# A change to a kernel

A Trainium2 kernel in raw Bass. Each change is traced through the code before it is run; then its result is given, and at the end why.

## The inputs

From the reference program:

~~~python
D_MODEL = 1024
BATCH = 1
SEQ = 512
DEPTH = 1
DEC_BATCH = 8
DEC_SEQ = 1
PAST_LEN = 4096
PAGE_SIZE = 128
SB_HEADS = 8
SB_HEAD_DIM = 64
SB_WIDTH = SB_HEADS * SB_HEAD_DIM
SB_BLOCK = 128
SB_BIAS_HI = -2.0
SB_BIAS_LO = -10.0
GLA_HEADS = 4
GLA_DK = 64
GLA_DV = 128
GLA_KW = GLA_HEADS * GLA_DK
GLA_VW = GLA_HEADS * GLA_DV
GLA_GATE_RANK = 16
GLA_GATE_TAU = 16.0
GLA_CHUNK = 64
PEER_HEADS = 8
PEER_N_KEYS = 128
PEER_N_EXPERTS = PEER_N_KEYS * PEER_N_KEYS
PEER_TOPK = 16
PEER_QDIM = 256
PEER_HALF = PEER_QDIM // 2
PEER_BLOCK = 256
PLE_DIM = 256
RMS_EPS = 1e-6
_IN_SIZES = (SB_WIDTH, SB_WIDTH, SB_WIDTH,
             GLA_KW, GLA_KW, GLA_VW, GLA_VW,
             GLA_GATE_RANK,
             D_MODEL, D_MODEL)
IN_COLS = sum(_IN_SIZES)
_IN_SPLITS = tuple(int(s) for s in np.cumsum(_IN_SIZES)[:-1])
kernel_name = 'hybrid_stickbreak_gla_peer_step'
~~~

The reference program's inputs, by name, type and shape:

~~~text
x_prompt: float32 [1, 512, 1024]
x_sample: float32 [8, 1, 1024]
p_prompt: float32 [1, 1, 512, 256]
p_sample: float32 [1, 8, 1, 256]
cache_k: float32 [1, 320, 128, 8, 64]
cache_v: float32 [1, 320, 128, 8, 64]
state_gla: float32 [1, 8, 4, 64, 128]
page_table: int32 [8, 32]
norm1_g: float32 [1, 1024]
w_in: float32 [1, 1024, 5136]
b_gate: float32 [1, 2, 1024]
qa_norm_g: float32 [1, 64]
ka_norm_g: float32 [1, 64]
sb_bias: float32 [1, 8]
w_alpha: float32 [1, 16, 256]
b_alpha: float32 [1, 256]
ob_norm_g: float32 [1, 128]
w_up_a: float32 [1, 512, 1024]
w_up_b: float32 [1, 512, 1024]
w_o: float32 [1, 1024, 1024]
norm2_g: float32 [1, 1024]
w_peer_q: float32 [1, 1024, 2048]
peer_sub_keys: float32 [1, 8, 2, 128, 128]
expert_u: float32 [1, 16384, 1024]
expert_v: float32 [1, 16384, 1024]
norm3_g: float32 [1, 1024]
w_ple: float32 [1, 256, 1024]
w_ple_gate: float32 [1, 1024, 1024]
~~~

## The kernel

This version passes the check below. Parts that the changes do not touch are left out, as marked.

~~~python
from contextlib import ExitStack
import numpy as np
import concourse.bass as bass
from concourse import mybir
F32 = mybir.dt.float32
U32 = mybir.dt.uint32
I32 = mybir.dt.int32
ALU = mybir.AluOpType
ACT = mybir.ActivationFunctionType
AX = mybir.AxisListType
P = 128
D = 1024
KD = D // P
SEQ = 512
NB = 8
T = SEQ + NB
HALF = T // 2
HALVES = ((0, HALF), (HALF, T))
NT = SEQ // P
ROWS = [P] * NT + [NB]
PASS_COLS = ((0, 2 * P), (2 * P, T))
PASS_TILES = ((0, 1), (2, 3, NT))
H = 8
HD = 64
# ... lines 25 to 27 left out
NCH = SEQ // CHUNK
RANK = 16
TAU = 16.0
PAGES = 32
PAGE_ROW = H * HD
# ... lines 33 to 52 left out
V_AFTER = {2: 2, 3: 3, 5: 4, 6: 5, 7: 6}
KEYS_BANK = (6, 1, 1, 1)
Z_BANKS = ((2, 3, 4), (5, 6, 7))
Y_BANK = 1
Z_PARTS = (((0, 0),), ((1, 0), (3, 384)), ((2, 0),))
Z_AT = {0: 0, 1: 512, 3: 896, 2: 1024}
Z_COLS = 1280
BEHIND_AT = {0: 512, 1: 768}
# ... lines 61 to 66 stand in the diff
EARLY_KEYS = (2, 3, 3, 13)
GATE_KEYS = (4, 4, 4, 4, 4, 4, 2, 0)
V_IN_GATES = {4: ((4, 0), (4, 1)), 5: ((4, 2), (4, 3)), 6: ((4, 4), (4, 5)), 7: ((4, 6), (4, 7))}
V_IN_WO = {0: ((5, 0),), 1: ((5, 1), (5, 2)), 2: ((5, 3), (5, 4)), 3: ((5, 5), (5, 6)), 4: ((5, 7),),
           5: ((6, 0), (6, 1)), 6: ((6, 2), (6, 3)), 7: ((6, 4), (6, 5))}
V_IN_PQ = {0: (6, 6), 1: (7, 0), 2: (7, 2), 3: (7, 4), 4: (7, 6)}
FOLD_WO = {2: 4, 6: 5}
FOLD_PQ = {3: 6, 5: 7}
FIRST_QUERIES, FIRST_LISTS = 10, 7
QUERIES_AT = ({-1: 9, 0: 10, 1: 11, 3: 12, 4: 13, 5: 14, 6: 15},
              {g: j for j, g in enumerate((49, 50, 51, 52, 55, 56, 57, 58, 61, 62, 63, 64, 67, 68, 69, 70))})
# ... lines 78 to 95 left out
S_QA, S_KA, S_QB, S_KB, S_VA, S_VB, S_RB, S_GA, S_GB = 0, 4, 8, 10, 12, 16, 20, 24, 32
S_UP, S_WO, S_PQ, S_END = 40, 48, 56, 72
FRONT = (*range(S_QA, S_KA), *range(S_QB, S_VA), *range(S_VB, S_RB), *range(S_VA, S_VB), *range(S_KA, S_QB), *range(S_RB, S_GA))
# ... lines 99 to 119 left out
def _consts():
    i, j = np.arange(P)[:, None], np.arange(P)[None, :]
    pieces = [
        ("ident", i == j),
        ("mean_head", (i // HD == j // HD) / float(HD)),
# ... lines 125 to 139 left out
        ("chunk_reset", np.broadcast_to(np.arange(SEQ) % CHUNK != 0, (P, SEQ))),
# ... lines 141 to 146 left out
N_CONST = _consts().shape[1] - SEQ
V_G1, V_QG, V_KG, V_BA, V_BG, V_OG, N_VEC = 0, 8, 9, 10, 12, 28, 29
class Steps:
    def __init__(self, eng, own):
        self.eng, self.own, self.count, self.last = eng, own, {}, None
    def also(self, op, *args, signal=None, **kw):
        sem = signal if signal is not None else self.own
        key = sem.name
        self.count[key] = self.count.get(key, 0) + 1
        op(*args, **kw).then_inc(sem, 1)
        self.last = (sem, self.count[key])
# ... lines 158 to 160 left out
    def then(self, op, *args, signal=None, **kw):
        self.settle()
        self.also(op, *args, signal=signal, **kw)
# ... lines 164 to 169 left out
def build(nc, A):
    with ExitStack() as ctx:
        COLS = 53200
        arena = ctx.enter_context(nc.sbuf_tensor("arena", [P, COLS], F32))
        bank = [ctx.enter_context(nc.psum_tensor(f"bank{i}", [P, 512], F32))[:, :] for i in range(8)]
# ... lines 175 to 178 left out
        kept, at = lay(0, [("consts", N_CONST), ("vecs", 32), ("wring", RING_W * 1024)])
        zone1 = at
        first, end1 = lay(zone1, [
            ("qk", 8 * T), ("qkb", 4 * T), ("vab", 5 * 1024), ("cum", 2 * SEQ), ("qt", 2 * SEQ), ("kt", 2 * SEQ),
            ("qe", 2 * SEQ), ("states", 2 * (NCH + 1) * GDV), ("ob_tmp", 3 * T)])
# ... lines 184 to 191 left out
        front2, zone3 = lay(zone2, [("xn", 8 * T), ("srb", 4 * T)])
        back2, end2 = lay(zone2, [("h1B", 3 * D), ("xn2B", 3 * D)])
        assert end2 <= zone3
        front3, zone4 = lay(zone3, [("kdr", 2 * SEQ), ("ob", 4 * T)])
        assert zone4 - zone3 >= max(8 * (2 * P + NB), 2 * D + 2 * T)
        front4, end4 = lay(zone4, [
            ("xT", 8 * T), ("zs", 2048), ("part", 1024), ("kring", RING_K * PAGE_ROW),
            ("vring", RING_V * PAGE_ROW), ("la", 2 * T), ("abT", T), ("pt", NB * PAGES), ("abw", KD * HP // 2), ("alw", 256),
# ... lines 200 to 215 left out
        vecs = view("vecs")
        ident = cst("ident")
        wring = view("wring").rearrange("p (s c) -> p s c", s=RING_W)
        qk = view("qk").rearrange("p (m t) -> p m t", m=8)
# ... lines 220 to 227 left out
        xs_pad = states[:, 4].rearrange("p m e -> p (m e)").rearrange("p (k c) -> p k c", k=KD)
# ... lines 229 to 232 left out
        la_tmp = view("ob_tmp")[:, 0:2 * T]
        tmp = arena[:, tmp_at:end1]
        assert tmp_at >= maps["kt"][0]
        xn = view("xn").rearrange("p (m t) -> p m t", m=8)
        srb = view("srb").rearrange("p (m t) -> p m t", m=4)
        chunk_reset = arena[:, zone3:zone3 + SEQ]
        kdr = view("kdr").rearrange("p (t m c) -> p t m c", t=NT, m=2)
        kd = view("ob")[:, 0:2 * SEQ].rearrange("p (m t) -> p m t", m=2)
        ob = view("ob").rearrange("p (m t) -> p m t", m=4)
        yaT = arena[:, zone3:zone3 + 4 * T].rearrange("p (m t) -> p m t", m=4)
        xT = view("xT").rearrange("p (m t) -> p m t", m=8)
        qbc = view("xT")[:, 0:NB * PAGE_ROW].rearrange("p (b c) -> p b c", b=NB)
# ... lines 245 to 248 left out
        qa_sq = view("vring")[:, 0:2 * T].rearrange("p (u t) -> p u t", u=2)
        qa_std = view("vring")[:, 2 * T:6 * T].rearrange("p (u t) -> p u t", u=4)
# ... lines 251 to 262 left out
        mean_column, eps_column = gsmall[:, 32:33], gsmall[:, 33:34]
# ... lines 264 to 311 left out
        pT = arena[:, zone3 + 2 * D:zone3 + 2 * D + 2 * T].rearrange("p (m t) -> p m t", m=2)
# ... lines 313 to 346 left out
        for j in range(4):
            tile_items(S_QA + j, "qk", j)
# ... lines 349 to 361 left out
        for j in range(4, 8):
            tile_items(S_QA + j, "qk", j)
# ... lines 364 to 372 left out
        consts_landed, reset_landed, table_landed = sem("consts_landed"), sem("reset_landed"), sem("table_landed")
        vecs_landed, sq_dve = sem("vecs_landed"), sem("sq_dve")
        wab_landed, state_landed = sem("wab_landed"), sem("state_landed")
        sq_ready, mean1, std1, xn_ready = sem("sq_ready"), sem("mean1"), sem("std1"), sem("xn_ready")
        proj_ready, proj_taken, kstep = sem("proj_ready"), sem("proj_taken"), sem("kstep")
        qksq, qkmean, qkstd, qk_done = sem("qksq"), sem("qkmean"), sem("qkstd"), sem("qk_done")
        qb_ready, qb_taken, qb_landed, front_set = (sem(n) for n in ("qb_ready", "qb_taken", "qb_landed", "front_set"))
# ... lines 380 to 419 left out
        def slot_free(n):
            if n < FRONT_USES:
                s = FRONT[n]
                if s in ends:
                    return proj_ready, ends[s]
# ... lines 425 to 436 left out
        def page_numbers(engine, first, count):
            return nc.values_load_multi_w_load_instructions(
                page_table[0:1, first:first + count], engines=[engine], min_val=0, max_val=A["cache_k"].shape[0] - 1,
                skip_runtime_bounds_check_because="the entries of the page table are pages of the cache")[1]
        def item_bank(i):
            return bank[i % 6] if i < LATE_ITEM else bank[4 + i % 2]
# ... lines 443 to 450 left out
        def _(sp):
            def stream(a, b):
                for n in range(a, b):
                    if n >= RING_W:
                        sp.wait_ge(*slot_free(n - RING_W))
                    sp.dma_start(wring[:, n % RING_W], A["w_stream"][stream_tile(n)]).then_inc(w_in_slot[n % RING_W], 16)
            for k in range(4):
# ... lines 458 to 464 stand in the diff
            sp.wait_ge(front_set, 4)
            sp.dma_start(abw[:, :, 0:RANK], A["w_ab"]).then_inc(wab_landed, 16)
            for g in range(4):
                sp.dma_start(alw[32 * g:32 * g + RANK], A["w_alpha"]).then_inc(wab_landed, 16)
            sp.dma_start(bias_row, A["sb_bias"].partition_broadcast(P)).then_inc(wab_landed, 16)
            sp.wait_ge(xn_ready, KD + 2)
# ... lines 471 to 476 stand in the diff
            stream(8, 16)
            sp.wait_ge(table_landed, 16)
            read_numbers = {}
            def early_pages(first, end):
                for n in range(first, end):
                    if n % RING_V == 0:
                        read_numbers[n // RING_V] = page_numbers(mybir.EngineType.SP, n, RING_V)
# ... lines 484 to 487 left out
            stream(16, 21)
            sp.wait_ge(proj_taken, LATE_ITEM)
            sp.wait_ge(vs_taken, 2)
            sp.dma_start(A["new_v"][0:SEQ].rearrange("(t p) c -> p t c", p=P), vab[:, 0:NT, 0:512]).then_inc(out_done, 16)
            sp.dma_start(A["new_v"][SEQ:T], vab[0:NB, NT, 0:512]).then_inc(out_done, 16)
            sp.wait_ge(sc_ready, 4)
            sp.dma_start(sstate, A["state"]).then_inc(state_landed, 16)
            stream(21, 22)
            early_pages(RING_V, RING_V + HALF_V)
            stream(22, 23)
            early_pages(RING_V + HALF_V, 2 * RING_V)
            stream(23, FRONT_USES)
# ... lines 500 to 502 left out
            stream(FRONT_USES, FRONT_USES + 1)
            early_pages(3 * RING_V, 4 * RING_V)
            stream(FRONT_USES + 1, FRONT_USES + 2)
            early_pages(4 * RING_V, 5 * RING_V)
            stream(FRONT_USES + 2, FRONT_USES + RING_W)
            sp.wait_ge(qk_done, 8)
            sp.dma_start(A["new_kT"].rearrange("(m p) t -> p m t", p=P), qk[:, 4:8]).then_inc(out_done, 16)
# ... lines 510 to 515 left out
            for m in range(8):
                stream(gate_use(0, m, 0) + RING_W, gate_use(0, m, 0) + 2 * RING_W)
# ... lines 518 to 524 left out
            stream(wo_use(0, 3), pq_use(0, 3))
# ... lines 526 to 546 left out
            stream(pq_use(0, 3), pq_use(0, 8))
            other_first_lists()
            stream(pq_use(0, 8), pq_use(0, 11))
            other_lists(0, 0)
            stream(pq_use(0, 11), pq_use(0, 15))
            other_lists(0, 1)
            stream(pq_use(0, 15), gate_use(1, 0, 0))
            other_lists(0, 2)
            stream(gate_use(1, 0, 0), gate_use(1, 2, 0))
            other_lists(0, 3)
            stream(gate_use(1, 2, 0), gate_use(1, 3, 0))
            other_lists(1, 0)
            stream(gate_use(1, 3, 0), gate_use(1, 5, 0))
            other_lists(1, 1)
            stream(gate_use(1, 5, 0), gate_use(1, 7, 0))
            other_lists(1, 2)
            stream(gate_use(1, 7, 0), wo_use(1, RING_W))
            sp.dma_start(h1B[:, 0:2], A["x_rows"][2 * P:SEQ].rearrange("(t p) c -> p t c", p=P)).then_inc(rows_landed, 16)
            sp.dma_start(h1B[0:NB, 2], A["x_rows"][SEQ:T]).then_inc(rows_landed, 16)
            other_lists(1, 3)
            stream(wo_use(1, RING_W), pq_use(1, RING_W))
# ... lines 568 to 576 left out
            for j in range(16):
                if j + RING_W < 16:
                    stream(pq_use(1, j + RING_W), pq_use(1, j + RING_W + 1))
# ... lines 580 to 593 left out
            for n, (a, b) in enumerate(((0, 4), (4, 6), (6, 8))):
# ... lines 595 to 631 left out
            for q in range(4):
                sp.dma_start(A["y"][SEQ:T, chunk(q)], h1_quarters[group(q)]).then_inc(out_done, 16)
            sp.wait_ge(out_done, 16 * 14)
        @block.gpsimd
        def _(pool):
            c = Steps(pool, pool_steps)
            pool.memset(mean_column, 1.0 / D).then_inc(front_set, 1)
            pool.memset(eps_column, EPS).then_inc(front_set, 1)
            pool.memset(view("abw"), 0.0).then_inc(front_set, 1)
            pool.memset(alw, 0.0).then_inc(front_set, 1)
            pool.memset(xs_pad, 0.0).then_inc(front_set, 1)
# ... lines 643 to 695 left out
                            rows = (expert_sw[:, t % 2] if s % 2 else expert[:, t])[:, first_slot(t, i) + s:first_slot(t, i) + s + 1]
                        pool.indirect_dma_start(gring[:, s, :], None, A["experts"],
                                                bass.IndirectOffsetOnAxis(ap=rows, axis=0)).then_inc(g_landed[s], 16)
        @block.scalar
        def _(act):
            c = Steps(act, act_steps)
            A_ = nc.scalar.activation
# ... lines 703 to 708 stand in the diff
                c.also(A_, out, mean, ACT.Ln, bias=eps_column)
                c.then(A_, out, out, ACT.Exp, scale=-0.5, signal=signal)
            logs_and_exps()
            for half, (a, b) in enumerate(HALVES):
                act.wait_ge(mean1, half + 1)
                inverse_root(view("zs")[:, a:b], bank[6 + half][:, 0:HALF], std1)
            act.wait_ge(consts_landed, 16)
            def take(i):
                kind, j, half = items[i]
                act.wait_ge(proj_ready, i + 1)
                a, b = HALVES[half]
                src = item_bank(i)[:, 0:HALF]
                if kind == "qk":
                    c.also(A_, qk[:, j, a:b], src, ACT.Copy, signal=proj_taken)
                elif kind == "ab":
                    c.also(A_, abT[:, a:b], src, ACT.Copy, signal=proj_taken)
                elif kind == "qkb":
                    c.also(A_, qkb[:, j, a:b], src, ACT.Copy, scale=(GDK ** -0.5 if j < 2 else 1.0), signal=proj_taken)
                elif kind == "alpha":
                    c.also(A_, la[:, j, a:b], src, ACT.Identity, bias=vecs[:, V_BA + j:V_BA + j + 1], signal=proj_taken)
                elif kind in ("va", "vb"):
                    o = 0 if kind == "va" else 512
                    out = vab[:, j, o:o + 512] if j < NT else vs_sums[kind == "va"]
                    c.also(A_, out, item_bank(i), ACT.Copy, signal=proj_taken)
                else:
                    a, b = PASS_COLS[0]
                    c.also(A_, srb[:, j, a:b], item_bank(i)[:, 0:b - a], ACT.Silu, signal=proj_taken)
            def take_sample_rows(n):
                act.wait_ge(vs_ready, n + 1)
                o = (512, 0)[n]
                c.also(A_, vab[0:NB, NT, o:o + 512], bank[6 + n][0:NB, :], ACT.Copy, signal=vs_taken)
# ... lines 740 to 743 left out
            def squares(j):
                if j in (2, 3):
                    act.wait_ge(qkmean, 2 * (j - 1))
                elif j == 7:
                    act.wait_ge(qk_done, 5)
                for half, (a, b) in enumerate(HALVES):
                    if half == 0:
                        c.settle()
                    c.also(A_, norm_buffers(j)[0][:, a:b], qk[:, j, a:b], ACT.Square, signal=qksq)
            def roots(j):
                for half, (a, b) in enumerate(HALVES):
                    act.wait_ge(qkmean, 2 * j + half + 1)
                    inverse_root(norm_buffers(j)[1][:, a:b], bank[6 + half][:, 0:HALF], qkstd)
            def key_root(j, half):
                a, b = HALVES[half]
                act.wait_ge(qkmean, 2 * j + half + 1)
                inverse_root(norm_buffers(j)[1][:, a:b], bank[6][:, 0:HALF], qkstd)
            def take_tile(i):
                take(i)
                take(i + 1)
            def sample_query_roots():
                act.wait_ge(qb_ready, 2)
                c.also(A_, q_gain, bank[5][:, P:2 * P], ACT.Copy)
                for u in range(2):
# ... lines 768 to 780 stand in the diff
            roots(3)
            take(10)
            take(11)
            take_tile(AB_ITEM)
            for i in range(AB_ITEM + 2, VB_ITEM):
                take(i)
            act.wait_ge(la_in, 1)
            c.then(A_, la_tmp, la_tmp, ACT.Exp, scale=-1.0)
            c.then(A_, la_tmp, la_tmp, ACT.Ln, bias=1.0, signal=gla_e)
            for t in range(2):
                take(VB_ITEM + t)
            flat = lambda x: x.rearrange("p m t -> p (m t)")
            act.wait_ge(la_in, 2)
            c.also(A_, flat(qt), flat(kt), ACT.Exp, scale=1.0 / TAU, signal=gla_e)
            c.then(A_, flat(kt), flat(kt), ACT.Exp, scale=-1.0 / TAU, signal=gla_e)
            c.also(A_, flat(kd), flat(kd), ACT.Exp, scale=1.0 / TAU, signal=gla_e)
            c.also(A_, flat(qe), flat(cum), ACT.Exp, scale=1.0 / TAU, signal=gla_e)
            c.also(A_, sample_decay, la[:, :, SEQ:T], ACT.Exp, scale=1.0 / TAU, signal=gla_e)
            for i in range(VB_ITEM + 2, VB_ITEM + 5):
                take(i)
            take_sample_rows(0)
            for i in range(VB_ITEM + 5, LATE_ITEM):
                take(i)
            def two_samples(q):
                return zs[:, 512 * q:512 * q + 512]
            def sample_logs(q):
                act.wait_ge(zb_ready, q + 1)
                c.then(A_, part_l, part_l, ACT.Exp, scale=-1.0)
# ... lines 809 to 812 left out
            def take_v(b):
                act.wait_ge(v_done, b + 1)
                if V_NEXT[b]:
                    c.also(A_, v_cols[:, :, b], bank[V_BANK[b]][:, 0:4], ACT.Copy)
                    c.then(A_, bank[V_BANK[b]][:, :], cst("zero").to_broadcast([P, 512]), ACT.Copy, signal=v_taken)
                else:
                    c.also(A_, v_cols[:, :, b], bank[V_BANK[b]][:, 0:4], ACT.Copy, signal=v_taken)
            def take_rows(u):
                for par in range(2):
# ... lines 822 to 824 left out
                    c.also(A_, dst, src, ACT.Copy, signal=o_taken)
            late = lambda n: take(LATE_ITEM + n)
            for m in range(2):
                act.wait_ge(kd_tr, m + 1)
                c.also(A_, kdr[:, :, m, :], bank[m].rearrange("p (t c) -> p t c", t=NT), ACT.Copy, signal=kd_rows)
# ... lines 830 to 832 left out
            squares(4)
# ... lines 834 to 836 left out
            squares(5)
# ... lines 838 to 843 left out
            squares(6)
# ... lines 845 to 849 left out
            squares(7)
# ... lines 851 to 858 left out
            for par in range(2):
                act.wait_ge(so_ready, par + 1)
                src = bank[par][:, 0:16].rearrange("p (m b) -> p m b", m=2)
                dst = ob[:, :, SEQ:T].rearrange("p (m par) b -> p par m b", par=2)[:, par]
                c.also(A_, dst, src, ACT.Copy, signal=o_taken)
# ... lines 864 to 869 left out
            def ob_root(h):
                for half, (a, b) in enumerate(HALVES):
                    act.wait_ge(ob_mean, 2 * h + half + 1)
                    inverse_root(ob_tmp[:, h % 3, a:b], bank[4 + half][:, 0:HALF], ob_std)
# ... lines 874 to 894 left out
            def head_logs(h):
                _, soft = head_area(h)
                c.then(A_, soft, soft, ACT.Exp, scale=-1.0)
# ... lines 898 to 911 left out
            for h in range(H):
# ... lines 913 to 919 left out
                if h % 2 == 1:
                    act.wait_ge(y_ready, h // 2 + 1)
                    c.also(A_, yaT[:, h // 2, 0:SEQ], bank[Y_BANK][:, :], ACT.Copy, signal=y_taken)
                if h + 2 < H:
                    head_logs(h + 2)
            def gate_sigmoid(p, m, u):
# ... lines 926 to 933 left out
                c.also(A_, gtmp[:, m % 2, u, 0:b - a], bank[4 + u][:, 0:b - a], ACT.Sigmoid, bias=vecs[:, V_BG + j:V_BG + j + 1], signal=gate_taken)
# ... lines 935 to 940 left out
            def second_root(t):
# ... lines 942 to 946 left out
                c.then(A_, ssq[0:R, 5 + t:6 + t], ssq[0:R, t:t + 1], ACT.Sqrt, bias=cst("eps")[0:R], scale=1.0 / D, signal=h_std)
            def x2_columns(t):
# ... lines 949 to 951 left out
                if t < NT:
                    for k2 in range(2):
                        act.wait_ge(x2t_ready, 2 * t + k2 + 1)
                        c.also(A_, xn2T[p][:, 4 * k2:4 * k2 + 4, col:col + P],
                               bank[4 + 2 * (t % 2) + k2].rearrange("p (k c) -> p k c", k=4), ACT.Copy, signal=x2t_taken)
                else:
                    act.wait_ge(x2t_ready, 2 * NT + 1)
                    c.also(A_, xn2T[p][:, :, col:col + NB], bank[4][:, 0:64].rearrange("p (k c) -> p k c", k=8), ACT.Copy, signal=x2t_taken)
            def take_queries(p, j):
# ... lines 961 to 966 left out
                c.also(A_, qp[:, j % 2, 0:b - a], bank[4 + j % 2][:, 0:b - a], ACT.Copy, signal=pq_taken)
            def take_scores(p, j):
# ... lines 969 to 975 left out
                last = A_(s_ring[:, j % RING_S, 0:2 * P], bank[6 + j % 2][:, 0:2 * P], ACT.Copy)
                if p == 1:
                    last = A_(s_ring[0:NB, j % RING_S, 2 * P:3 * P], bank[6 + j % 2][0:NB, 2 * P:3 * P], ACT.Copy)
# ... lines 979 to 1004 left out
            for j in range(FIRST_QUERIES):
                if j in FOLD_PQ:
                    take_v(FOLD_PQ[j])
                if j == 5:
                    c.settle()
                    c.also(A_, yaT[:, :, SEQ:T], v_cols, ACT.Copy, signal=y_taken)
# ... lines 1011 to 1017 left out
            def h2_root(t):
# ... lines 1019 to 1023 left out
                c.then(A_, ssq[0:R, 5 + t:6 + t], ssq[0:R, t:t + 1], ACT.Sqrt, bias=cst("eps")[0:R], scale=1.0 / D, signal=h3_std)
            def x3_half(t, c2):
# ... lines 1026 to 1028 left out
                c.also(A_, columns[:, 4 * c2:4 * c2 + 4, 0:R],
                       bank[banks[c2]][:, 0:4 * R].rearrange("p (k c) -> p k c", k=4), ACT.Copy, signal=x3t_taken)
# ... lines 1031 to 1033 left out
            def ple_sigmoid_half(t, c2):
# ... lines 1035 to 1039 left out
                c.also(A_, rows[0:R, 512 * c2:512 * c2 + 512], bank[banks[c2]][0:R, :], ACT.Sigmoid, scale=rstd2[0:R, 5 + t:6 + t], signal=ple_sig)
# ... lines 1041 to 1070 left out
            def embeddings(g):
                for t, at in enumerate(EMBED_AT):
# ... lines 1073 to 1078 left out
            def slot_weights(t, i, g):
# ... lines 1080 to 1085 left out
                for s in (2 * g, 2 * g + 1):
                    slot = first_slot(t, i) + s
                    weight = sgate[:, s:s + 1] if samples else (gate_sw[:, t % 2] if s % 2 else gate[:, t])[:, slot:slot + 1]
                    last = A_(coef[:, s:s + 1], weight, ACT.Copy, scale=act_g[:, s:s + 1])
# ... lines 1090 to 1092 left out
                for s in (2 * g, 2 * g + 1):
                    rows, mask = (diag[:, s, 0:NB], cst("sample_of")) if samples else (diag[:, s], cst("ident64"))
                    last = A_(rows, mask, ACT.Copy, scale=coef[:, s:s + 1])
# ... lines 1096 to 1116 left out
            c.then(A_, last_std, last_sum, ACT.Sqrt, bias=cst("eps"), scale=1.0 / D, signal=h3_std)
# ... lines 1118 to 1126 left out
            c.also(A_, x3_quarters, bank[6][:, QUARTER:2 * QUARTER], ACT.Copy, signal=x3t_taken)
            act.wait_ge(token_sum, 1)
            c.also(A_, ssq[:, 5 + NT:6 + NT], bank[3][:, 0:1], ACT.Sqrt, bias=cst("eps"), scale=1.0 / D, signal=h3_std)
            ple_sigmoid_half(NT - 1, 1)
            act.wait_ge(xn3_ready, 2 * NT + 3)
            act.wait_ge(ple_ready, 4 * NT + 2)
            c.then(A_, sig_quarters, bank[7][:, 0:QUARTER], ACT.Sigmoid, scale=rstd2[:, 5 + NT:6 + NT], signal=ple_sig)
        @block.vector
        def _(dve):
            c = Steps(dve, dve_steps)
            V = nc.vector
            def absolute(out, x):
# ... lines 1139 to 1160 stand in the diff
                std = qa_std[:, j] if j < 4 else ob_tmp[:, (j - 4) % 3]
                c.then(V.scalar_tensor_tensor, out=qk[:, j], in0=qk[:, j], scalar=vecs[:, gain:gain + 1], in1=std,
                       op0=ALU.mult, op1=ALU.mult, signal=qk_done)
            z4 = zs.rearrange("p (b h g) -> p b g h", b=NB, h=H)
            key_steps = [0]
            def multiply_keys(n):
                i, b = n % K_QUADS, n // (PAGES // QUAD)
                dve.wait_ge(k_landed[i], 16 * QUAD * (n // K_QUADS + 1))
                four = kring[:, QUAD * i:QUAD * i + QUAD]
                V.tensor_tensor(four, four, qbc[:, b:b + 1, :].to_broadcast([P, QUAD, PAGE_ROW]), ALU.mult).then_inc(k_mul, 1)
            def sum_heads(n):
                i, b, first = n % K_QUADS, n // (PAGES // QUAD), PAGES - QUAD - QUAD * (n % (PAGES // QUAD))
                dve.wait_ge(k_mul, n + 1)
                V.tensor_reduce(z4[:, b:b + 1, first:first + QUAD, :].rearrange("p a c h -> p (a c) h"),
                                kring[:, QUAD * i:QUAD * i + QUAD].rearrange("p u (h d) -> p u h d", d=HD), AX.X, ALU.add).then_inc(k_sum, 1)
# ... lines 1176 to 1184 left out
            def scores_bias(q):
# ... lines 1186 to 1189 left out
                brow = bias_row.rearrange("p (b h g) -> p b h g", b=1, g=1).to_broadcast([P, 2, H, PAGES])
                c.also(V.tensor_tensor, zb3, zb3, brow, ALU.add)
                c.then(absolute, part_l, two_samples(q), signal=zb_ready)
            def scores_softplus(q):
                dve.wait_ge(dec_l, q + 1)
                c.also(V.scalar_tensor_tensor, out=part_l, in0=two_samples(q), scalar=0.0, in1=part_l, op0=ALU.max, op1=ALU.add)
                c.then(V.tensor_tensor_scan, part_sum, cst("page_reset"), part_l, 0.0, ALU.mult, ALU.add, signal=dec_sp)
            def scores_argument(q):
                dve.wait_ge(dec_z, q + 1)
                c.also(V.tensor_tensor, two_samples(q), two_samples(q), bank[KEYS_BANK[q]][:, :], ALU.add, signal=dec_arg)
            def own_heads(b):
# ... lines 1201 to 1206 left out
                own = cst("own_head").rearrange("p (h o) -> p h o", o=1).to_broadcast([P, H, HD])
                by_head = lambda x: x.rearrange("p (h d) -> p h d", d=HD)
                c.also(V.tensor_tensor, by_head(v_own[b % 2]), by_head(bank[V_BANK[b]][:, :]), own, ALU.mult, signal=v_masked)
# ... lines 1210 to 1219 left out
            dve.wait_ge(proj_taken, VB_ITEM)
# ... lines 1221 to 1226 left out
            for m in range(2):
                c.also(V.tensor_tensor_scan, cum[:, m], chunk_reset, la[:, m, 0:SEQ], 0.0, ALU.mult, ALU.add)
# ... lines 1229 to 1231 left out
            c.also(V.tensor_tensor, chunks(kt), ch, ch[:, :, CHUNK // 2 - 1:CHUNK // 2].to_broadcast([P, 2 * NCH, CHUNK]), ALU.subtract)
            c.also(V.tensor_tensor, chunks(kd), ch[:, :, CHUNK - 1:CHUNK].to_broadcast([P, 2 * NCH, CHUNK]), ch, ALU.subtract, signal=la_in)
# ... lines 1234 to 1236 left out
            c.also(V.tensor_tensor, kd, kd, qkb[:, 2:4, 0:SEQ], ALU.mult, signal=gla_in)
            c.also(V.tensor_tensor, qt, qt, qkb[:, 0:2, 0:SEQ], ALU.mult)
            c.also(V.tensor_tensor, kt, kt, qkb[:, 2:4, 0:SEQ], ALU.mult, signal=gla_in)
            c.then(V.tensor_tensor, qe, qe, qkb[:, 0:2, 0:SEQ], ALU.mult)
            c.also(V.memset, states[:, 0], 0.0, signal=gla_in)
            keys(12)
            mask4 = cst("gla_mask").rearrange("p (a c) -> p a c", a=1).to_broadcast([P, 4, P])
            def gla_masks(u):
                for par in range(2):
                    dve.wait_ge(sc_ready, 2 * u + par + 1)
                    c.also(V.tensor_tensor, sc_v[:, par], bank[2 + par].rearrange("p (a c) -> p a c", a=4), mask4, ALU.mult, signal=sc_done)
            def gla_states(u):
                dve.wait_ge(u_ready, u + 1)
                for ch4 in range(4):
                    cc = 4 * u + ch4
                    c.settle()
                    for m in range(2):
                        ub = cc % 2
                        ucol = (ch4 // 2 * 2 + m) * P
                        c.also(V.scalar_tensor_tensor, out=states[:, cc + 1, m], in0=states[:, cc, m],
                               scalar=chunk_decay[:, m * NCH + cc:m * NCH + cc + 1], in1=bank[ub][:, ucol:ucol + P],
                               op0=ALU.mult, op1=ALU.add, signal=states_done if (cc in (3, 7) and m == 1) else None)
            def sample_state(b):
                dve.wait_ge(vb_ready, b + 1)
                for par in range(2):
                    rows = slice(64 * par, 64 * par + 64)
                    for m in range(2):
                        v_b = bank[b % 2][rows, (2 * m + par) * GDV:(2 * m + par + 1) * GDV]
                        last = V.scalar_tensor_tensor(out=sstate[rows, b, m], in0=v_b, scalar=qkb[rows, 2 + m, SEQ + b:SEQ + b + 1],
                                                      in1=sstate[rows, b, m], op0=ALU.mult, op1=ALU.add)
# ... lines 1267 to 1284 left out
            dec = sample_decay.rearrange("p m (b o) -> p b m o", o=1).to_broadcast([P, NB, 2, GDV])
            c.then(V.tensor_tensor, sstate, sstate, dec, ALU.mult)
# ... lines 1287 to 1295 left out
            def ob_norm(h):
                dve.wait_ge(ob_std, 2 * (h + 1))
                (a, b), (a2, b2) = PASS_COLS
                c.also(V.scalar_tensor_tensor, out=srb[:, h, a:b], in0=ob[:, h, a:b], scalar=vecs[:, V_OG:V_OG + 1], in1=srb[:, h, a:b],
                       op0=ALU.mult, op1=ALU.mult)
                c.also(V.scalar_tensor_tensor, out=srb[:, h, a2:b2], in0=ob[:, h, a2:b2], scalar=vecs[:, V_OG:V_OG + 1],
                       in1=ob_tmp[:, h % 3, a2:b2], op0=ALU.mult, op1=ALU.mult)
                c.then(V.tensor_tensor, srb[:, h, a:b], srb[:, h, a:b], ob_tmp[:, h % 3, a:b], ALU.mult, signal=yb_ready)
# ... lines 1304 to 1308 left out
            for h in range(H):
# ... lines 1310 to 1313 left out
                c.also(V.tensor_tensor, soft, logits, soft, ALU.add, signal=att_sp)
                behind_1, behind_0 = logits[:, BEHIND_AT[1]:BEHIND_AT[1] + P], logits[:, BEHIND_AT[0]:BEHIND_AT[0] + 2 * P]
                c.then(V.tensor_tensor, behind_1, soft[:, Z_AT[2] + P:Z_AT[2] + 2 * P], soft[:, Z_AT[3]:Z_AT[3] + P], ALU.add)
                c.then(V.tensor_tensor, behind_0[:, 0:P], soft[:, Z_AT[1] + P:Z_AT[1] + 2 * P], soft[:, Z_AT[2]:Z_AT[2] + P], ALU.add)
                c.also(V.tensor_tensor, behind_0[:, P:2 * P], soft[:, Z_AT[1] + 2 * P:Z_AT[1] + 3 * P], behind_1, ALU.add, signal=att_sp)
# ... lines 1319 to 1325 left out
            def mix_rows(p, m):
# ... lines 1327 to 1332 left out
                c.also(V.tensor_tensor, gates[:, 0], gates[:, 0], bank[6][:, 0:b - a], ALU.mult, signal=up_taken)
                c.also(V.tensor_tensor, gates[:, 1], gates[:, 1], bank[7][:, 0:b - a], ALU.mult, signal=up_taken)
                c.then(V.tensor_tensor, mix[:, m, 0:b - a], gates[:, 0], gates[:, 1], ALU.add, signal=mix_ready)
            def add_rows(p, half):
                dve.wait_ge(rows_landed, 16 if p == 0 else 48)
                for n, t in enumerate(PASS_TILES[p]):
# ... lines 1339 to 1341 left out
                    c.also(V.tensor_tensor, hh, hh, bank[wo_bank(p, half, n)][0:R, :], ALU.add, signal=wo_taken)
            def second_norm(p):
                dve.wait_ge(second_landed, 32)
                for t in PASS_TILES[p]:
# ... lines 1346 to 1348 left out
                    c.then(V.scalar_tensor_tensor, out=xn2row(t)[0:R], in0=h1row(t)[0:R], scalar=rstd2[0:R, t:t + 1], in1=g2[0:R],
                           op0=ALU.mult, op1=ALU.mult, signal=xn2_ready)
# ... lines 1351 to 1405 left out
            def select_end(t, heads, exped, done):
# ... lines 1407 to 1413 left out
                c.also(V.tensor_reduce, den[0:R, heads], top[0:R, 1, heads], AX.X, ALU.add)
                c.then(V.reciprocal, den[0:R, heads], den[0:R, heads])
                c.then(V.tensor_tensor, gate[0:R, t, slots].rearrange("p (h k) -> p h k", h=each), top[0:R, 1, heads],
                       den[0:R, heads].rearrange("p (h o) -> p h o", o=1).to_broadcast([R, each, TOPK]), ALU.mult, signal=done)
# ... lines 1418 to 1477 left out
            def residual(t):
                dve.wait_ge(g_used, 64 * t + 4 * rounds_of(t) + 4)
                for n, part in enumerate((0, 2)):
                    c.settle()
                    for c2 in range(2):
                        hh = h1row(t)[:, 512 * c2:512 * c2 + 512]
                        c.also(V.tensor_tensor, hh, hh, bank[part + c2][:, :], ALU.add, signal=h2_ready if c2 and n == 1 else None)
            def third_norm(t):
                R = ROWS[t]
                dve.wait_ge(late_landed, 96)
                c.then(V.tensor_tensor, xn2row(t)[0:R], h1row(t)[0:R], g3[0:R], ALU.mult, signal=xn3_ready)
                dve.wait_ge(h3_std, t + 1)
                c.also(V.reciprocal, rstd2[0:R, 5 + t:6 + t], ssq[0:R, 5 + t:6 + t], signal=xn3_ready)
            def embed(t):
# ... lines 1492 to 1494 left out
                for c2 in range(2):
                    dve.wait_ge(ple_ready, embedding_made(t, c2))
                    ff = rows[0:R, 512 * c2:512 * c2 + 512]
                    c.also(V.tensor_tensor, ff, ff, bank[banks[c2]][0:R, :], ALU.mult)
                c.then(V.tensor_tensor, h1row(t)[0:R], h1row(t)[0:R], rows[0:R], ALU.add, signal=y_out)
            def rb_rows(m):
# ... lines 1501 to 1503 left out
                c.also(V.tensor_tensor, silu, silu, bank[4 + m % 2][:, 0:b - a], ALU.mult)
                c.then(V.tensor_tensor, srb[:, m, a:b], srb[:, m, a:b], silu, ALU.mult, signal=rb_done)
# ... lines 1506 to 1530 left out
            def embeddings(g):
                for t, at in enumerate(EMBED_AT):
# ... lines 1533 to 1536 left out
            def slot_dots(t, i, s):
                dve.wait_ge(g_landed[s], 16 * (t * ROUNDS + i + 1))
                x_rows = sx if is_sample_round(t, i) else xsw[:, t % 2] if s % 2 else xn2row(t)
                last = V.tensor_tensor_reduce(gring[:, s, 0:D], gring[:, s, 0:D], x_rows, 1.0, 0.0,
                                              ALU.mult, ALU.add, dot[:, s:s + 1])
                if s % 2 == 1:
                    last.then_inc(dots, 1)
            def quarter_tables():
                c.also(V.tensor_tensor, one_group, cst("ident64")[:, 0:PAGE_COLS], cst("ident64")[:, PAGE_COLS:HP], ALU.add)
# ... lines 1546 to 1548 left out
                c.then(V.tensor_copy, same_token.rearrange("p (q t) -> p q t", q=4),
                       one_group.rearrange("p (q t) -> p q t", q=1).to_broadcast([P, 4, PAGE_COLS]), signal=quarters_set)
# ... lines 1551 to 1568 left out
            for c2, cols in enumerate(last_cols):
                c.then(V.tensor_tensor, last_h[:, cols], last_h[:, cols], bank[c2][:, :], ALU.add)
                c.then(V.tensor_tensor, last_h[:, cols], last_h[:, cols], bank[2 + c2][:, :], ALU.add, signal=h2_ready if c2 else None)
                c.then(V.tensor_tensor, last_row[:, cols], last_h[:, cols], g3[:, cols], ALU.mult, signal=xn3_ready)
            def last_embed(c2):
# ... lines 1574 to 1576 left out
                c.also(V.tensor_tensor, fin[:, cols], fin[:, cols], bank[embedding_banks(NT - 1)[c2]][:, :], ALU.mult)
                c.then(V.tensor_tensor, last_h[:, cols], last_h[:, cols], fin[:, cols], ALU.add, signal=y_out)
# ... lines 1579 to 1591 left out
            c.also(V.tensor_tensor, h1_quarters, h1_quarters, bank[6][:, 0:QUARTER], ALU.add, signal=h2_ready)
            c.then(V.tensor_tensor, xn3_quarters, h1_quarters, g3_quarters, ALU.mult, signal=xn3_ready)
            dve.wait_ge(h3_std, NT + 1)
            c.also(V.reciprocal, rstd2[:, 5 + NT:6 + NT], ssq[:, 5 + NT:6 + NT], signal=xn3_ready)
            last_embed(1)
            dve.wait_ge(ple_sig, 2 * NT + 1)
            dve.wait_ge(ple_ready, 4 * (NT - 1) + 3)
            c.also(V.tensor_tensor, sig_quarters, sig_quarters, bank[7][:, QUARTER:2 * QUARTER], ALU.mult)
            c.then(V.tensor_tensor, h1_quarters, h1_quarters, sig_quarters, ALU.add, signal=y_out)
        @block.tensor
        def _(pe):
# ... lines 1603 to 1615 stand in the diff
            def item(i):
                if i >= LATE_ITEM + 2:
                    pe.wait_ge(proj_taken, i - 1)
                elif i >= LATE_ITEM:
                    pe.wait_ge(proj_taken, LATE_ITEM)
                elif i >= 6:
                    pe.wait_ge(proj_taken, i - 5)
                return item_bank(i)
            made_items = [0]
            def project_half(s, half, cols=None):
                w = weights(FRONT.index(s)).rearrange("p (k c) -> p k c", k=KD)
# ... lines 1627 to 1636 stand in the diff
                    project_half(s, half)
            def head_means(j):
                pe.wait_ge(qksq, 2 * (j + 1))
                if j >= 1:
                    pe.wait_ge(qkstd, 2 * j)
                if j == 4:
                    pe.wait_ge(qb_taken, 1)
                sq = qa_sq[:, j % 2] if j < 4 else ob_tmp[:, (j - 4) % 3]
                for half, (a, b) in enumerate(HALVES):
                    mm(bank[6 + half][:, 0:HALF], cst("mean_head"), sq[:, a:b], start=True, stop=True).then_inc(qkmean, 1)
            def key_mean(j, half):
                a, b = HALVES[half]
                pe.wait_ge(qksq, 2 * (j + 1))
                pe.wait_ge(qkstd, 2 * j + half)
# ... lines 1651 to 1658 stand in the diff
                    for j in range(4):
# ... lines 1660 to 1668 stand in the diff
                project_half(S_QA + j, 1)
                if j >= 1:
                    head_means(j - 1)
            project(S_QB)
            head_means(3)
            project_half(S_QB + 1, 0)
            project_half(S_QB + 1, 1)
            pe.wait_ge(wab_landed, 96)
            for a, b in HALVES:
                out = item(made_items[0])[:, 0:HALF]
                made_items[0] += 1
                for k in range(KD):
                    rows = slice(32 * (k % 4), 32 * (k % 4) + 32)
                    last = mm(out[rows], abw[:, k], xn[:, k, a:b], start=(k < 4), stop=(k >= 4), skip_group_check=True)
                last.then_inc(proj_ready, 1)
            for j in range(2, 4):
                project(S_QB + j)
            pe.wait_ge(proj_taken, AB_ITEM + 2)
            for m in range(2):
                for a, b in HALVES:
                    mm(item(made_items[0])[:, 0:HALF], alw[:, m * P:m * P + P], abT[:, a:b], start=True, stop=True).then_inc(proj_ready, 1)
                    made_items[0] += 1
            def fold_samples(n):
                i = VB_ITEM + 5 * n + 4
                pe.wait_ge(proj_taken, i + 1)
# ... lines 1694 to 1697 left out
            pe.wait_ge(xn_ready, KD + 1)
            for s0 in (S_VB, S_VA):
                for q in range(4):
                    w = weights(FRONT.index(s0 + q)).rearrange("p (k c) -> p k c", k=2)
                    for t in range(NT):
                        out = item(made_items[0] + t) if q == 0 else bank[(made_items[0] + t) % 6]
                        for kk in range(2):
                            k = 2 * q + kk
                            last = mm(out[:, :], xn[:, k, t * P:t * P + P], w[:, kk], start=(k == 0), stop=(k == KD - 1))
                        if q == 3:
                            last.then_inc(proj_ready, 1)
                    if q % 2 == 1:
                        out = item(made_items[0] + NT) if q == 1 else bank[(made_items[0] + NT) % 6]
                        for k in range(2 * q - 2, 2 * q + 2):
                            rows = slice(32 * (k % 4), 32 * (k % 4) + 32)
                            wk = weights(FRONT.index(s0 + k // 2)).rearrange("p (k c) -> p k c", k=2)[:, k % 2]
                            last = mm(out[rows], xs_pad[:, k], wk, start=(k < 4), stop=(k >= 4), skip_group_check=True)
                            if k in (2 * q - 1, 3):
                                last.then_inc(kstep, 1)
                            elif k == KD - 1:
                                last.then_inc(proj_ready, 1)
                    if s0 == S_VA and q == 0:
                        fold_samples(0)
                made_items[0] += 5
# ... lines 1722 to 1729 left out
            zrow = cst("zero").to_broadcast([P, 512])
            def v_page(b, n, group):
                slot, landed, count = value_slot(b * PAGES + n)
                pe.wait_ge(landed, count)
# ... lines 1734 to 1753 left out
            pe.wait_ge(proj_taken, LATE_ITEM)
# ... lines 1755 to 1810 left out
            def sample_values(b):
# ... lines 1812 to 1816 left out
                mm(bank[b % 2][:, :], ident[0:NB, b:b + 1].to_broadcast([NB, P]), vab[0:NB, NT, 512:1024], start=True, stop=True).then_inc(vb_ready, 1)
# ... lines 1818 to 1862 left out
            pe.wait_ge(proj_taken, N_ITEMS)
            pe.wait_ge(o_taken, 6)
            for h in range(GH):
# ... lines 1866 to 1868 left out
                for half, (a, b) in enumerate(HALVES):
                    mm(bank[4 + half][:, 0:HALF], wide("mean_gdv"), ob_tmp[:, h % 3, a:b], start=True, stop=True).then_inc(ob_mean, 1)
# ... lines 1871 to 2185 left out
def kernel(x_prompt, x_sample, p_prompt, p_sample, cache_k, cache_v, state_gla, page_table, norm1_g, w_in, b_gate,
# ... lines 2187 to 2207 left out
    vecs = np.concatenate([
# ... lines 2209 to 2246 left out
    sp = r["gla_prompt_out"].reshape(2, GDK, 2, GDV).transpose(2, 0, 1, 3).reshape(1, 1, GH, GDK, GDV)
# ... lines 2248 to 2250 left out
~~~

## The check

Each version is built for the chip and then run in the instruction-level simulator with its race detector on. The run must end, and the outputs must be finite and agree with the reference within bounds. A version can fail by a data race, a semaphore race, a deadlock, NaN or inf, wrong values, a read of memory that it has not written, or a refusal by the build. The simulator fills memory that was never written with NaN and refuses most reads of bytes that still belong to an earlier tile.

## Change 1, to the kernel above

~~~diff
--- before.py
+++ after.py
@@ -61,6 +61,7 @@
 FOLD_AT = {1: 1, 4: 2}
 PAGES_BESIDE = {0: 2, 1: 2, 3: 0, 2: 0}
 HALF_HD = 32
+RAW_ITEMS = 4
 V_IN_HEADS = (((1, 7),), ((2, 0), (2, 1), (2, 2)), ((2, 3), (2, 4)), ((2, 5), (2, 6), (2, 7)), ((3, 0), (3, 1)),
               ((3, 2), (3, 3)), ((3, 4), (3, 5)), ((3, 6), (3, 7)))
 HEAD_KEYS = (4, 4, 4, 3, 3, 3, 3, 2)
@@ -458,7 +459,9 @@
                 sp.dma_start(xT[:, 2 * k:2 * k + 2], A["xT"][:, 2 * k:2 * k + 2]).then_inc(x_landed[k], 16)
                 if k == 0:
                     sp.dma_start(vecs[:, 0:N_VEC], A["vecs"]).then_inc(vecs_landed, 16)
-            stream(0, 2)
+                elif k == 1:
+                    stream(0, 1)
+            stream(1, 2)
             sp.dma_start(view("consts"), A["consts"][:, 0:N_CONST]).then_inc(consts_landed, 16)
             stream(2, 3)
             sp.dma_start(last_q_weights, A["w_stream"][S_QA + 3]).then_inc(qb_landed, 16)
@@ -471,6 +474,7 @@
             for j in range(4):
                 sp.dma_start(scratch_q[:, P * j:P * j + P], q_rows[PAGE_COLS * j:PAGE_COLS * j + NB]).then_inc(qb_landed, 16)
             sp.wait_ge(qb_landed, 16 + 64)
+            sp.wait_ge(proj_ready, RAW_ITEMS)
             sp.dma_start(view("xT")[:, 0:NB * PAGE_ROW], scratch_q.rearrange("b c -> (b c)").partition_broadcast(P)).then_inc(qb_landed, 16)
             stream(3, 8)
             sp.dma_start(chunk_reset, A["consts"][:, N_CONST:N_CONST + SEQ]).then_inc(reset_landed, 16)
@@ -703,6 +707,8 @@
             for k in range(0, KD, 2):
                 act.wait_ge(x_landed[k // 2], 16)
                 c.also(A_, qk[:, k], xT[:, k], ACT.Square, signal=sq_ready)
+                act.wait_ge(vecs_landed, 16)
+                c.then(A_, xT[:, k], xT[:, k], ACT.Copy, scale=vecs[:, V_G1 + k:V_G1 + k + 1], signal=sq_ready)
             act.wait_ge(front_set, 2)
             logs_and_exps = lambda: act.preload_act_table_set("natural_log_exp_and_others")
             def inverse_root(out, mean, signal):
@@ -768,13 +774,15 @@
                     c.also(A_, q_dump[:, head_part(u)], bank[5][:, head_part(u)], ACT.Square, accum_out=q_root[:, u:u + 1])
                 c.then(A_, q_root, q_root, ACT.Ln, bias=eps_column, scale=1.0 / HD)
                 c.then(A_, q_root, q_root, ACT.Exp, scale=-0.5, signal=qb_taken)
-            act.wait_ge(xn_ready, KD)
+            c.count[proj_taken.name] = RAW_ITEMS
             for j in range(4):
-                take(2 * j)
+                if 2 * j >= RAW_ITEMS:
+                    take_tile(2 * j)
+                else:
+                    act.wait_ge(proj_taken, 2 * j + 2)
+                squares(j)
                 if j == 0:
                     sample_query_roots()
-                take(2 * j + 1)
-                squares(j)
                 if j >= 1:
                     roots(j - 1)
             take_tile(8)
@@ -1139,22 +1147,36 @@
                 return V.scalar_tensor_tensor(out=out, in0=x, scalar=-1.0, in1=x, op0=ALU.mult, op1=ALU.max)
             for k in range(1, KD, 2):
                 dve.wait_ge(x_landed[k // 2], 16)
-                c.also(V.tensor_tensor, qk[:, k], xT[:, k], xT[:, k], ALU.mult, signal=sq_dve)
-            dve.wait_ge(vecs_landed, 16)
+                c.also(V.tensor_tensor, qk[:, k], xT[:, k], xT[:, k], ALU.mult)
+                dve.wait_ge(sq_ready, k)
+                c.then(V.tensor_tensor, qk[:, k], qk[:, k], qk[:, k - 1], ALU.add, signal=sq_dve)
+                dve.wait_ge(vecs_landed, 16)
+                c.also(V.tensor_scalar, xT[:, k], xT[:, k], vecs[:, V_G1 + k:V_G1 + k + 1], None, ALU.mult, signal=sq_dve)
+            c.also(V.tensor_scalar, vecs[:, V_QG:V_QG + 1], vecs[:, V_QG:V_QG + 1], HD ** -0.5, None, ALU.mult, signal=qb_ready)
             rstd = view("zs")[:, 0:T]
             dve.wait_ge(std1, 2)
+            dve.wait_ge(sq_ready, KD)
+            dve.wait_ge(sq_dve, KD)
+            dve.wait_ge(front_set, 5)
+            c.also(V.tensor_tensor, xs_pad[:, :, 0:NB], xT[:, :, SEQ:T],
+                   rstd[:, SEQ:T].rearrange("p (k b) -> p k b", k=1).to_broadcast([P, KD, NB]), ALU.mult, signal=xn_ready)
+            def take_raw(i):
+                dve.wait_ge(proj_ready, i + 1)
+                a, b = HALVES[i % 2]
+                c.also(V.tensor_tensor, qk[:, i // 2, a:b], item_bank(i)[:, 0:HALF], rstd[:, a:b], ALU.mult, signal=proj_taken)
+            for i in range(2):
+                take_raw(i)
             for k in range(KD):
-                c.also(V.scalar_tensor_tensor, out=xn[:, k], in0=xT[:, k], scalar=vecs[:, V_G1 + k:V_G1 + k + 1], in1=rstd,
-                       op0=ALU.mult, op1=ALU.mult, signal=xn_ready)
-            dve.wait_ge(front_set, 5)
-            c.then(V.tensor_copy, xs_pad[:, :, 0:NB], xn[:, :, SEQ:T], signal=xn_ready)
-            dve.wait_ge(consts_landed, 16)
-            c.also(V.tensor_scalar, vecs[:, V_QG:V_QG + 1], vecs[:, V_QG:V_QG + 1], HD ** -0.5, None, ALU.mult, signal=qb_ready)
+                if k == 6:
+                    take_raw(2)
+                c.also(V.tensor_tensor, xn[:, k], xT[:, k], rstd, ALU.mult, signal=xn_ready)
             dve.sem_inc(k_sum, K_QUADS)
             dve.wait_ge(qb_taken, 1)
             for u in range(2):
                 c.also(V.scalar_tensor_tensor, out=q_rows[:, head_part(u)], in0=bank[5][:, head_part(u)], scalar=q_root[:, u:u + 1],
                        in1=q_gain[:, head_part(u)], op0=ALU.mult, op1=ALU.mult, signal=xn_ready if u else None)
+            take_raw(3)
+            dve.wait_ge(consts_landed, 16)
             def head_norm(j):
                 gain = V_QG if j < 4 else V_KG
                 dve.wait_ge(qkstd, 2 * (j + 1))
@@ -1603,13 +1625,6 @@
             mm, tr = nc.tensor.matmul, nc.tensor.transpose
             wide = lambda name: cst(name).to_broadcast([P, P])
             pe.wait_ge(front_set, 2)
-            for k in range(KD):
-                pe.wait_ge(sq_dve if k % 2 else sq_ready, k // 2 + 1)
-                for half, (a, b) in enumerate(HALVES):
-                    last = mm(bank[6 + half][:, 0:HALF], mean_column.to_broadcast([P, P]), qk[:, k, a:b], start=(k == 0), stop=(k == KD - 1))
-                    if k == KD - 1:
-                        last.then_inc(mean1, 1)
-            pe.wait_ge(consts_landed, 16)
             def weights(n):
                 pe.wait_ge(w_in_slot[n % RING_W], 16 * (n // RING_W + 1))
                 return wring[:, n % RING_W]
@@ -1627,10 +1642,11 @@
                 a, b = cols or HALVES[half]
                 out = item(made_items[0])[:, 0:b - a]
                 made_items[0] += 1
+                x = xT if made_items[0] <= RAW_ITEMS else xn
                 for k in range(KD):
-                    if s == S_QA and half == 0:
-                        pe.wait_ge(xn_ready, k + 1)
-                    last = mm(out, w[:, k], xn[:, k, a:b], start=(k == 0), stop=(k == KD - 1))
+                    if made_items[0] == RAW_ITEMS + 1:
+                        pe.wait_ge(xn_ready, k + 2)
+                    last = mm(out, w[:, k], x[:, k, a:b], start=(k == 0), stop=(k == KD - 1))
                 last.then_inc(proj_ready, 1)
             def project(s):
                 for half in range(2):
@@ -1651,8 +1667,9 @@
                 mm(bank[6][:, 0:HALF], cst("mean_head"), ob_tmp[:, (j - 4) % 3, a:b], start=True, stop=True).then_inc(qkmean, 1)
             def sample_queries():
                 pe.wait_ge(qb_ready, 1)
+                pe.wait_ge(consts_landed, 16)
                 mm(bank[5][:, P:2 * P], vecs[:, V_QG:V_QG + 1].to_broadcast([P, P]), ident, start=True, stop=True)
-                pe.wait_ge(xn_ready, KD + 1)
+                pe.wait_ge(xn_ready, 1)
                 pe.wait_ge(qb_landed, 16)
                 tiles = [(weights(j) if j < 3 else last_q_weights).rearrange("p (k c) -> p k c", k=KD) for j in range(4)]
                 for k in range(KD):
@@ -1660,9 +1677,26 @@
                         last = mm(bank[5][PAGE_COLS * j:PAGE_COLS * j + PAGE_COLS, 0:P], xs_pad[:, k], tiles[j][:, k],
                                   start=(k == 0), stop=(k == KD - 1), skip_group_check=True)
                 last.then_inc(qb_ready, 1)
-            for j in range(4):
+            def first_item():
+                w = weights(0).rearrange("p (k c) -> p k c", k=KD)
+                made_items[0] = 2
+                for k in range(1, KD, 2):
+                    pe.wait_ge(sq_dve, k)
+                    for half, (a, b) in enumerate(HALVES):
+                        last = mm(bank[6 + half][:, 0:HALF], mean_column.to_broadcast([P, P]), qk[:, k, a:b], start=(k == 1), stop=(k == KD - 1))
+                        if k == KD - 1:
+                            last.then_inc(mean1, 1)
+                    pe.wait_ge(sq_ready, k + 1)
+                    pe.wait_ge(sq_dve, k + 1)
+                    for half, (a, b) in enumerate(HALVES):
+                        for kk in (k - 1, k):
+                            last = mm(item_bank(half)[:, 0:HALF], w[:, kk], xT[:, kk, a:b], start=(kk == 0), stop=(kk == KD - 1))
+                        if k == KD - 1:
+                            last.then_inc(proj_ready, 1)
+            first_item()
+            for j in range(1, 4):
                 project_half(S_QA + j, 0)
-                if j == 0:
+                if j == 1:
                     sample_queries()
                 elif j == 2:
                     pe.wait_ge(xn_ready, KD + 2)
~~~

### Trace

1. Hunks in order.
 - `RAW_ITEMS = 4` is new.
 - SP queue: `stream(0, 1)` moves between the `xT` loads, and a `proj_ready >= 4` wait is added before the broadcast over `xT`.
 - ACT prologue: `xT[:, k]` for even k is scaled in place by the gain, and `sq_ready` now reaches 8.
 - ACT q loop: items 0 to 3 are no longer taken there, `c.count` for `proj_taken` starts at 4, and `squares(j)` precedes `sample_query_roots`.
 - DVE: pair sums go into `qk[:, k]`, odd `xT[:, k]` is scaled in place, and `sq_dve` reaches 8. `xs_pad` is computed directly, `take_raw` drains items 0 to 3, `xn` becomes a product of two tensors, and the consts wait moves down.
 - PE: the mean loop and consts wait go. `first_item` interleaves means (banks 6, 7) with items 0 and 1 (banks 0, 1). Items 2 and 3 read `xT`, and `sample_queries` moves to j=1.

2. `sq_ready` by hand on ACT: k=0 gives Square 1, Copy 2; k=2 gives 3, 4; k=6 gives 7, 8. The Copy uses `c.then`, so the square has finished reading `xT[:, k]` before it is overwritten. DVE's `dve.wait_ge(sq_ready, k)` is 1, 3, 5, 7, which is the square of k-1 each time. The gain column is read after `vecs_landed`. A per-partition scale on a Copy appears elsewhere in the kernel (`scale=act_g[:, s:s+1]`), and the Trainium skill gives ACTIVATE pointer scales.

3. `sq_dve`: for k=1 the add is 1 and the scale 2; for k=7 they are 7 and 8. The add is a `c.then`, which settles on the DVE square, so `qk[:, k]` is complete and `xT[:, k]` has been read when the scale overwrites it. The add itself does not touch `xT`. The raw squares therefore feed the mean, not the gained ones.

4. PE `first_item`: for k=1 it waits `sq_dve >= 1`, then `mean_column` by `qk[:, 1]` with start. It then waits `sq_ready >= 2` and `sq_dve >= 2`, and multiplies `xT` 0 and 1. A middle trip, k=5, waits 5, 6, 6. At k=7 it waits 7, 8, 8; the stop flags fall there, `mean1` gets 1 and 2, and `proj_ready` 1 and 2. Four accumulation groups are open, each in its own bank, so no start clears another group's bits. The weights wait `w_in_slot[0]`, issued by SP unconditionally after the second `xT` pair.

5. Is `rstd` sound? ACT waits `mean1` 1 and 2, and DVE waits `std1 >= 2`. All eight gained columns are covered by `sq_ready >= 8` and `sq_dve >= 8`. `xs_pad[:, :, 0:NB]` is [128,8,8], `xT[:, :, SEQ:T]` is [128,8,8], and the `rstd` tail is broadcast from [128,1,8]. The pool memset is covered by `front_set >= 5`. This is `xn_ready` 1.

6. `take_raw(0)` and `(1)` overwrite `qk[:, 0]`, last read by the DVE add, whose completion is in `sq_dve >= 8`. `take_raw(2)` overwrites `qk[:, 1]`, read by PE's mean matmul; `std1 >= 2` follows `mean1`, hence that matmul. The scale is a token-wise factor, so multiplying after the projection equals normalising before it.

7. `xn_ready` totals: `xs_pad` 1, eight `xn` columns 2 to 9, `q_rows` 10. Item 4 has `made_items[0] == 5`, and waits `k + 2`, from 2 to 9, before column k. Later `KD + 1` waits mean all `xn`, and `KD + 2` means `q_rows`, as SP needs. `sample_queries` now waits 1, which only `xs_pad` can supply.

8. Could the two producers of `proj_taken` race? DVE gives 1 to 4. ACT waits 2 at j=0 and 4 at j=1, and increments first in `take_tile(4)`, giving 5 and 6. Its counter was set to 4, so a later settle matches. DVE's settle at 4 cannot be met by ACT. PE's item 6 waits 1 for bank 0 and item 9 waits 4 for bank 3, all from DVE. Ordered.

9. Is there a wait cycle? DVE's `take_raw(2)` at k=6 wants `proj_ready` 3. PE makes item 2 from `xT` and tile 1, with no `xn` wait since `made_items[0]` is 3. PE then needs `qb_ready` 1 (DVE, early), consts and `xn_ready` 1, and posts `qb_ready` 2. ACT, past `proj_taken >= 2` and `squares(0)`, posts `qb_taken`; DVE writes `q_rows`, then waits `proj_ready` 4. PE makes item 3 straight after `sample_queries`. ACT at j=1 waits `proj_taken` 4, then squares and `roots(0)`. PE `head_means(0)` needs only `qksq >= 2`, already posted. At j=2 PE waits `xn_ready` 2 to 9 and then 10, all reachable. No cycle.

10. Bank 5 holds the sample queries, then item 5. PE waits `xn_ready >= 10` between the halves of j=2, after the DVE reads; those follow `qb_taken`, after the ACT reads. Bank 6 is rewritten by `head_means(0)` after `qksq >= 2`, behind ACT's root reads. Closed.

11. `sample_queries` reads ring slots 0 to 2 after `proj_ready` 2 may already have released slot 0. Does a refill overtake it? SP issues only tiles 0, 1 and 2 before its `xn_ready >= KD + 2` wait. That count follows `q_rows`, `qb_taken` and `qb_ready` 2, the increment on the last sample matmul. Any refill comes later.

12. The broadcast over `xT` needs every `xT` reader finished. DVE's `xn` reads are under `xn_ready` 10, and PE's items 0 to 3 under the new `proj_ready >= 4`. Item 3 needs only tile 1, so SP is not waiting on its own later stream. Closed by that wait.

13. `head_norm` reads `vecs` V_QG and `qk` on DVE. Its `qkstd` wait follows ACT's `proj_taken` and `qb_ready` waits, so the DVE writes are complete. `take_raw(3)` precedes the key sums that reuse `zs`, and they come behind the `qkstd` wait of `head_norm(0)`, which follows ACT's `proj_taken >= 4`.

14. Two lifetimes moved: `rstd` in `zs` is read until `take_raw(3)`, and `squares(0)` writes `vring[0:T]` possibly before PE has read `last_q_weights`. Where `last_q_weights`, `q_gain` and `q_dump` lie is left out, and any Pool wait on the renumbered semaphores is too. Nothing printed shows an overlap.

15. Weighing: every printed count, bank and operand closes. The riskiest new access is the PE read of `xT` for item 3 against SP's broadcast, closed by `sp.wait_ge(proj_ready, RAW_ITEMS)`. The remaining doubt is an unseen alias with `zs` or `vring`, which would be a data race. The forecast is a pass.

Verdict before the run: it passes the check (chance of passing: 75 in 100).

### Result

The version passed the check. It also gave the right result on a Trainium2 chip.

## Why change 1 passed

A near version failed with a data race:

~~~text
RaceCondition: Single-core race (core 0)
READ(arena) without proper synchronization with prior op WRITE(arena) which is Activation instruction #26, but this READ is only synchronized with Activation instructions through #24.
Prior Instruction I-6432 : ACT Activation wait:S[proj_ready]>=5 out=[dt.float32@arena_set+5526:[[53200, 128], [1, 260]]] in=[dt.float32@bank4_set:[[512, 128], [1, 260]], 0, 1, 0] func=ActivationFunctionType.Copy  update:S[proj_taken]++1
[cut]
~~~

From that version to this one:

~~~diff
--- before.py
+++ after.py
@@ -775,4 +775,5 @@
                 c.then(A_, q_root, q_root, ACT.Ln, bias=eps_column, scale=1.0 / HD)
                 c.then(A_, q_root, q_root, ACT.Exp, scale=-0.5, signal=qb_taken)
+            c.count[proj_taken.name] = RAW_ITEMS
             for j in range(4):
                 if 2 * j >= RAW_ITEMS:
~~~

The easiest place to break is the shared `proj_taken`. In the printed code before this change only ACT raised it, so ACT's private tally in `Steps` equalled the semaphore. Now DVE's `take_raw` supplies counts 1 to 4, and ACT's first increments, in `take_tile(4)`, make 5 and 6. `c.count[proj_taken.name] = RAW_ITEMS` starts ACT's tally at 4, so `last` becomes (`proj_taken`, 6), and the `c.settle()` in `squares(2)` waits for both ACT copies.

Without the line the tally says 2, a value DVE passed earlier, so that settle holds nothing back. The message agrees: the prior WRITE waits `S[proj_ready]>=5`, reads `bank4_set`, is 260 wide and updates `proj_taken`, which is `take(4)` filling `qk[:, 2, 0:260]`. The reader is synchronised only through Activation #24, while the write is #26. The reader is cut off; it is likely the Square in `squares(2)`.

The deciding rule comes from the code and the message: a wait orders a read only if its value needs the writer's own increment or one that comes after the write is complete. The body of `settle` is left out, so its wait on `last` is inferred. The Trainium skill's Vector page likewise reports that AWS's compiler treats a same-engine read-after-write as needing a semaphore.

The trace in hindsight. The forecast was right. Step 8 decided it: it counted DVE's 1 to 4 and ACT's 5 and 6, and closed on the seeded counter, the line the near version lacks. Steps 7, 9 and 12 recount correctly: `xn_ready` ends at 10, no wait cycle appears, and the broadcast waits `proj_ready` 4. Step 14 rested on left-out lines for the `zs` and `vring` aliases and unseen Pool waits; the pass settles these for the simulator, and the chip run gave the right result. Step 15 ranked the `xT` broadcast as riskiest; no run shown tests removing that wait.

To carry over. When a second engine begins to raise a semaphore that another engine's helper counts privately, check that the helper's starting tally includes the other engine's increments, and that no self-wait can be met without its own.
